# A change to a kernel

A Trainium2 kernel in Tile. Each change is traced through the code before it is run; then its result is given, and at the end why.

## The inputs

From the reference program:

~~~python
D_MODEL = 1024
BATCH = 1
SEQ = 256
DEPTH = 2
N_MIXERS = 4
D_FF = 2816
N_MOD = 9
EPS = 1e-6
Q_BLOCK = 128
GRID_W = 64
POOL_WINDOWS = (2, 4, 8, 16)
N_POOL = len(POOL_WINDOWS)
POOL_GROUP = D_MODEL // N_POOL
DIFF_HEADS = 8
DIFF_HEAD_DIM = D_MODEL // DIFF_HEADS // 2
DIFF_V_DIM = 2 * DIFF_HEAD_DIM
ROPE_THETA = 500000.0
ROT_DIM = DIFF_HEAD_DIM // 4
GQA_HEADS = 8
GQA_KV_HEADS = 2
GQA_HEAD_DIM = D_MODEL // GQA_HEADS
GQA_GROUP = GQA_HEADS // GQA_KV_HEADS
GQA_Q_DIM = GQA_HEADS * GQA_HEAD_DIM
GQA_KV_DIM = GQA_KV_HEADS * GQA_HEAD_DIM
AXIAL_THETA = 10000.0
AXIAL_DIM = GQA_HEAD_DIM // 2
CONV_WIDTH = 3
kernel_name = "hybrid_interleaved_adaln_encoder"
_drawn_inputs = setup_inputs
def setup_inputs(seed: int = 0) -> dict:
    key = jax.random.key(seed)
    ks = jax.random.split(key, 24)
    def nrm(k, shape, scale):
        return jax.random.normal(k, shape, jnp.float32) * scale
    D = D_MODEL
    return {
        "x": nrm(ks[0], (BATCH, SEQ, D), 1.0),
        "c": nrm(ks[1], (BATCH, D), 1.0),
        "mod_w": nrm(ks[2], (DEPTH, D, N_MOD * D), 0.5 * D ** -0.5),
        "mod_b": nrm(ks[3], (DEPTH, N_MOD * D), 0.02),
        "norm_g": 1.0 + nrm(ks[4], (DEPTH, 3, D), 0.1),
        "ffn_w_gu": nrm(ks[5], (DEPTH, 2, D, 2 * D_FF), D ** -0.5),
        "ffn_w_down": nrm(ks[6], (DEPTH, 2, D_FF, D), D_FF ** -0.5),
        "pool_w": nrm(ks[7], (N_POOL, POOL_GROUP, POOL_GROUP), POOL_GROUP ** -0.5),
        "pool_scale": 1.0 + nrm(ks[8], (D,), 0.1),
        "diff_w_qkv": nrm(ks[9], (D, 3 * D), D ** -0.5),
        "diff_lambda": nrm(ks[10], (4, DIFF_HEAD_DIM), 0.1),
        "diff_subln_g": 1.0 + nrm(ks[11], (DIFF_V_DIM,), 0.1),
        "diff_w_o": nrm(ks[12], (D, D), D ** -0.5),
        "gqa_w_qkv": nrm(ks[13], (D, GQA_Q_DIM + 2 * GQA_KV_DIM), D ** -0.5),
        "gqa_q_norm_g": 1.0 + nrm(ks[14], (GQA_HEAD_DIM,), 0.1),
        "gqa_k_norm_g": 1.0 + nrm(ks[15], (GQA_HEAD_DIM,), 0.1),
        "gqa_w_o": nrm(ks[16], (D, D), D ** -0.5),
        "conv_w_in": nrm(ks[17], (D, 3 * D), D ** -0.5),
        "conv_w": nrm(ks[18], (CONV_WIDTH, D), CONV_WIDTH ** -0.5),
        "conv_w_out": nrm(ks[19], (D, D), D ** -0.5),
        "final_g": 1.0 + nrm(ks[20], (D,), 0.1),
    }
def setup_inputs(seed=0):
    import zlib
    import numpy as np
    out = dict(_drawn_inputs(seed))
    spreads = {}
    factors = {'diff_lambda': 2.956, 'diff_subln_g': 2.836}
    for name, (base, spread) in spreads.items():
        noise = np.random.default_rng([zlib.crc32(name.encode()), seed]).standard_normal(out[name].shape)
        drawn = base * np.exp(spread * noise) if base else spread * noise
        out[name] = __import__('jax').numpy.asarray(drawn.astype(out[name].dtype))
    for name, factor in factors.items():
        out[name] = (out[name] * factor).astype(out[name].dtype)
    return out
~~~

## The kernel

This version passes the check below. Lines that stand in the diff are not repeated here, as marked.

~~~python
import math
from contextlib import ExitStack
import numpy as np
import concourse.bass as bass
import concourse.tile as tile
from concourse import mybir
from concourse.masks import make_identity
# ... lines 8 to 13 stand in the diff
P = 128
D = 1024
KD = D // P
T = 256
NT = T // P
DFF = 2816
KF = DFF // P
EPS = 1e-6
HEADS = 8
# ... lines 23 to 28 stand in the diff
    for g, win in enumerate(WINDOWS):
        lo = np.clip(t - win // 2, 0, T)
        hi = np.clip(t + win // 2, 0, T)
        for i in range(T):
            pool[g, lo[i]:hi[i], i] = 1.0 / (hi[i] - lo[i])
            pool[g, i, i] -= 1.0
    pool = pool.astype(np.float32).reshape(len(WINDOWS) * T, T)
    rot = 16
    inv = (np.float32(1.0) / np.float32(500000.0) ** (np.arange(0, rot, 2, dtype=np.float32) / np.float32(rot))).astype(np.float32)
    ang = (t.astype(np.float32)[None, :] * inv[:, None]).astype(np.float32)
    cos, sin = np.cos(ang), np.sin(ang)
    ct = np.ones((P, T), np.float32)
    st = np.zeros((P, T), np.float32)
    for o in (0, 64):
        ct[o:o + 8], ct[o + 8:o + 16] = cos, cos
        st[o:o + 8], st[o + 8:o + 16] = -sin, sin
    rope = np.stack([ct, st], axis=1)
    return {"k_pool": pool, "k_rope": np.ascontiguousarray(rope)}
@with_exitstack
def trunk(ctx: ExitStack, tc: tile.TileContext, x, c, mod_w, mod_b, norm_g, w_gu, w_down, pool_w, pool_scale,
          w_qkv, diff_lambda, subln_g, w_o, final_g, k_pool, k_rope, out):
# ... lines 50 to 61 stand in the diff
        return f"{s}_{uid[0]}"
# ... lines 63 to 79 stand in the diff
    hh = const([P, KD, T], "hh", F32R)
# ... lines 81 to 88 stand in the diff
         ("pscale", pool_scale.rearrange("(k p) -> k p", p=P), 8)],
        [("modb1", mod_b[1].rearrange("(k p) -> k p", p=P), 72),
         ("ng1", norm_g[1].rearrange("n (k p) -> (n k) p", p=P), 24),
         ("fg", final_g.rearrange("(k p) -> k p", p=P), 8),
# ... lines 93 to 148 stand in the diff
        elif p % 3 == 1:
            a = const([P, KD], f"A{i}{p}")
            V.scalar_tensor_tensor(a, m, 1.0, vec[f"ng{i}"][:, (p // 3) * 8:(p // 3) * 8 + 8], ALU.add, ALU.mult)
            vecs["A", i, p // 3] = a
        else:
            g = const([P, KD], f"G{i}{p}")
            if p // 3 != 1:
                V.tensor_scalar(g, m, 0.5, None, ALU.mult)
            elif i == 0:
                V.tensor_tensor(g, m, vec["pscale"], ALU.mult)
# ... lines 159 to 189 stand in the diff
            V.tensor_tensor(lo, src, hi.bitcast(F32), ALU.subtract)
        else:
# ... lines 192 to 212 stand in the diff
        for q in range(NT):
            PE.matmul(pt[:, q:q + 1], acc[:, q * P:(q + 1) * P], ones[:, 0:1], start=True, stop=True)
# ... lines 215 to 252 stand in the diff
        return t
    def ffn(i, s, ndef, nxt, parts_up, parts_down):
        n3 = 0 if s == 0 else 2
        if ndef:
# ... lines 257 to 276 stand in the diff
                    S.activation(sg, tg, AF.Silu, bias=cg)
                    cu = shift_of(pu)
                    tu = t1k()
# ... lines 280 to 322 stand in the diff
                pt = psum()
# ... lines 324 to 403 stand in the diff
        for q in range(NT):
            for k in range(NT):
                s_ = slice(k * T + q * P, k * T + (q + 1) * P)
                vi = u * 2 + k
# ... lines 408 to 496 stand in the diff
            pt, pn = psum(), psum()
            for k in range(4):
                j = half * 4 + k
                PE.transpose(pt[:, k * P:(k + 1) * P], xin[q][:, j * P:(j + 1) * P], ident)
                PE.transpose(pn[:, k * P:(k + 1) * P], xin[q][:, D + j * P:D + (j + 1) * P], ident)
            V.tensor_copy(xT[:, half * 4:half * 4 + 4, q * P:(q + 1) * P], pt.rearrange("p (k t) -> p k t", k=4))
            for k in range(4):
                j = half * 4 + k
                t = t1k(P)
# ... lines 506 to 517 stand in the diff
        for half in range(2):
            pt = psum()
            for k in range(4):
                j = half * 4 + k
                if q == 0:
                    S.activation(xT[:, j, :], xT[:, j, :], AF.Copy, scale=vec["fg"][:, j:j + 1])
                PE.transpose(pt[:, k * P:(k + 1) * P], xT[:, j, q * P:(q + 1) * P], ident)
            V.tensor_scalar(ot[:, half * 512:(half + 1) * 512], pt, rc[:, q:q + 1], None, ALU.mult)
        nc.sync.dma_start(out[0, q * P:(q + 1) * P, :], ot[:, :D])
_INS = ["x", "c", "mod_w", "mod_b", "norm_g", "ffn_w_gu", "ffn_w_down", "pool_w", "pool_scale", "diff_w_qkv",
        "diff_lambda", "diff_subln_g", "diff_w_o", "final_g"]
_OUTS = [((1, T, D), "float32")]
def kernel(**inputs):
    import concourse.bacc as _bacc
    from concourse.bass_utils import run_bass_kernel_spmd as _run
    nc = _bacc.Bacc("TRN2", target_bir_lowering=False, num_devices=1)
    feeds = {n: np.ascontiguousarray(inputs[n]) for n in _INS}
    feeds.update(shape_constants())
    arrays, args = {}, []
    for name, a in feeds.items():
        arrays[f"in_{name}_dram"] = a
        args.append(nc.dram_tensor(f"in_{name}_dram", a.shape, mybir.dt.from_np(a.dtype), kind="ExternalInput").ap())
    for i, (shape, dtype) in enumerate(_OUTS):
        args.append(nc.dram_tensor(f"out_{i}_dram", shape, mybir.dt.from_np(np.dtype(dtype)), kind="ExternalOutput").ap())
    with tile.TileContext(nc) as tc:
        trunk(tc, *args)
    r = _run(nc, [arrays], core_ids=[0])
    return r.results[0]["out_0_dram"]
~~~

## The check

Each version is built for the chip and then run in the instruction-level simulator with its race detector on. The run must end, and the outputs must be finite and agree with the reference within bounds. A version can fail by a data race, a semaphore race, a deadlock, NaN or inf, wrong values, a read of memory that it has not written, or a refusal by the build. The simulator fills memory that was never written with NaN and refuses most reads of bytes that still belong to an earlier tile. Tile gives a tile its slot at its first write; tiles of one tag take their slots in the order in which the code first writes them, while other ready work may be reordered; a deadlock over slots is found when the kernel is built.

## Change 1, to the kernel above

~~~diff
--- before.py
+++ after.py
@@ -8,6 +8,7 @@
 from concourse._compat import with_exitstack
 F32 = mybir.dt.float32
 F32R = mybir.dt.float32r
+I32 = mybir.dt.int32
 AF = mybir.ActivationFunctionType
 ALU = mybir.AluOpType
 AX = mybir.AxisListType
@@ -23,6 +24,10 @@
 WINDOWS = (2, 4, 8, 16)
 LAM_INIT = 0.8 - 0.6 * math.exp(-0.3)
 UW = 256
+RAW_BUFS = 4
+SPLIT_BUFS = 7
+LOOKAHEAD = 2
+U_BUFS = 9
 def shape_constants():
     t = np.arange(T)
     pool = np.zeros((len(WINDOWS), T, T), np.float64)
@@ -50,12 +55,11 @@
     nc = tc.nc
     V, S, PE = nc.vector, nc.scalar, nc.tensor
     cpool = ctx.enter_context(tc.tile_pool(name="cpool", bufs=1))
-    rawp = ctx.enter_context(tc.tile_pool(name="rawp", bufs=4))
-    hip = ctx.enter_context(tc.tile_pool(name="hip", bufs=3))
-    lop = ctx.enter_context(tc.tile_pool(name="lop", bufs=3))
+    rawp = ctx.enter_context(tc.tile_pool(name="rawp", bufs=RAW_BUFS))
+    hip = ctx.enter_context(tc.tile_pool(name="hip", bufs=SPLIT_BUFS))
+    lop = ctx.enter_context(tc.tile_pool(name="lop", bufs=SPLIT_BUFS))
     tmp = ctx.enter_context(tc.tile_pool(name="tmp", bufs=2))
-    ps = ctx.enter_context(tc.tile_pool(name="ps", bufs=6, space=bass.MemoryType.PSUM))
-    pss = ctx.enter_context(tc.tile_pool(name="pss", bufs=2, space=bass.MemoryType.PSUM))
+    ps = ctx.enter_context(tc.tile_pool(name="ps", bufs=4, space=bass.MemoryType.PSUM))
     uid = [0]
     def nm(s):
         uid[0] += 1
@@ -63,17 +67,25 @@
     def const(shape, name, dt=F32):
         return cpool.tile(shape, dt, tag=name, name=name)
     def psum():
-        return ps.tile([P, 512], F32, tag="mm", name=nm("mm"))
+        return ps.tile([P, 512], F32, tag="mm", name=nm("mm"), bufs=4)
+    def psum2():
+        return ps.tile([P, 512], F32, tag="hd", name=nm("hd"), bufs=2)
     def psmall():
-        return pss.tile([P, 512], F32, tag="st", name=nm("st"))
+        return ps.tile([P, 512], F32, tag="st", name=nm("st"), bufs=2)
     def t1k(n=T, tag="t", bufs=8):
         return tmp.tile([P, n], F32, tag=tag, name=nm(tag), bufs=bufs)
-    def tiny(n):
-        return tmp.tile([P, n], F32, tag="tiny", name=nm("tiny"), bufs=12)
+    def tiny(n, dt=F32):
+        return tmp.tile([P, n], dt, tag="tiny", name=nm("tiny"), bufs=12)
+    def col(v):
+        return v.rearrange("p (k o) -> p k o", o=1)
     ident = const([P, P], "ident")
     make_identity(nc, ident)
     ones = const([P, P], "ones")
     V.memset(ones, 1.0)
+    sel = const([P, 4], "sel")
+    V.memset(sel, 0.0)
+    for q in range(4):
+        V.memset(sel[q * 32:(q + 1) * 32, q:q + 1], 1.0 / 32)
     xT = const([P, KD, T], "xT")
     xh = const([P, KD, T + 2], "xh", F32R)
     xl = const([P, KD, T], "xl", F32R)
@@ -81,8 +93,6 @@
     hl = const([P, KD, T], "hl", F32R)
     ah = const([P, KF, T], "ah", F32R)
     al = const([P, KF, T], "al", F32R)
-    rows = [const([P, P], "rowsA"), const([P, P], "rowsB")]
-    vT = [const([P, P], "vTA"), const([P, P], "vTB")]
     layout = [
         [("c", c.rearrange("o (k p) -> (o k) p", p=P), 8), ("modb0", mod_b[0].rearrange("(k p) -> k p", p=P), 72),
          ("ng0", norm_g[0].rearrange("n (k p) -> (n k) p", p=P), 24),
@@ -93,56 +103,31 @@
          ("subln", subln_g.rearrange("(o p) -> o p", o=1), 1)],
     ]
     vec = {}
-    for r, t, items in zip(rows, vT, layout):
+    def load_vectors(n):
+        r = t1k(P)
+        t = const([P, P], f"vT{n}")
         o = 0
-        for name, src, n in items:
-            nc.sync.dma_start(r[o:o + n, :], src)
-            vec[name] = t[:, o:o + n]
-            o += n
+        for name, src, cnt in layout[n]:
+            nc.scalar.dma_start(r[o:o + cnt, :], src)
+            vec[name] = t[:, o:o + cnt]
+            o += cnt
         pt = psmall()
         PE.transpose(pt[:, :o], r[:o, :], ident[:o, :o])
         V.tensor_copy(t[:, :o], pt[:, :o])
+    load_vectors(0)
     cact = const([P, KD], "cact")
     S.activation(cact, vec["c"], AF.Silu)
     cwide = const([P, KD, 32], "cwide")
-    V.tensor_copy(cwide, cact.rearrange("p (k o) -> p k o", o=1).broadcast_to([P, KD, 32]))
-    sel = const([P, 1], "sel")
-    V.memset(sel, 1.0 / 32)
+    V.tensor_copy(cwide, col(cact).broadcast_to([P, KD, 32]))
     mod = [const([P, 72], "mod0"), const([P, 72], "mod1")]
-    def gemv_load(i, col, q):
+    vecs = {}
+    def gemv_load(i, p, hf, q):
         raw = rawp.tile([P, 2048], F32, tag="raw", name=nm("raw"))
         rv = raw.rearrange("p (k f) -> p k f", k=4)
-        nc.sync.dma_start(rv, mod_w[i, q * 512:(q + 1) * 512, col:col + 512].rearrange("(k p) f -> p k f", p=P))
+        c0 = p * D + hf * 512
+        nc.sync.dma_start(rv, mod_w[i, q * 512:(q + 1) * 512, c0:c0 + 512].rearrange("(k p) f -> p k f", p=P))
         return rv
-    def gemv_half(i, col, on_pe):
-        acc = tmp.tile([P, 512], F32, tag="gacc", name=nm("gacc"), bufs=2)
-        if on_pe:
-            pt = psmall()
-        for q in range(2):
-            rv = gemv_load(i, col, q)
-            for k in range(4):
-                kk = q * 4 + k
-                if on_pe:
-                    PE.matmul(pt[k * 32:(k + 1) * 32, :], cwide[:, kk, :], rv[:, k, :], start=(q == 0), stop=(q == 1),
-                              skip_group_check=True, tile_position=(0, k * 32))
-                elif kk == 0:
-                    V.tensor_scalar(acc, rv[:, k, :], cact[:, 0:1], None, ALU.mult)
-                else:
-                    V.scalar_tensor_tensor(acc, rv[:, k, :], cact[:, kk:kk + 1], acc, ALU.mult, ALU.add)
-            if q == 0:
-                yield
-        if on_pe:
-            S.activation(acc, pt, AF.Copy)
-        pt = psmall()
-        for m in range(4):
-            PE.matmul(pt[:, m:m + 1], acc[:, m * P:(m + 1) * P], sel if on_pe else ones[:, 0:1], start=True, stop=True)
-        c0 = col // P
-        V.tensor_tensor(mod[i][:, c0:c0 + 4], pt[:, 0:4], vec[f"modb{i}"][:, c0:c0 + 4], ALU.add)
-        yield
-    vecs = {}
-    def gemv_part(i, p, on_pe=False):
-        for hf in range(2):
-            yield from gemv_half(i, p * D + hf * 512, on_pe)
+    def mod_done(i, p):
         m = mod[i][:, p * 8:(p + 1) * 8]
         if p % 3 == 0:
             vecs["sh", i, p // 3] = m
@@ -159,31 +144,118 @@
             else:
                 V.tensor_copy(g, m)
             vecs["G", i, p // 3] = g
+    def gemv_pe(i, p):
+        for hf in range(2):
+            pt = psmall()
+            for q in range(2):
+                rv = gemv_load(i, p, hf, q)
+                for k in range(4):
+                    PE.matmul(pt[k * 32:(k + 1) * 32, :], cwide[:, q * 4 + k, :], rv[:, k, :], start=(q == 0),
+                              stop=(q == 1), skip_group_check=True, tile_position=(0, k * 32))
+            row = t1k(512, "u", U_BUFS)
+            S.activation(row, pt, AF.Copy)
+            pt = psmall()
+            for m in range(4):
+                PE.matmul(pt[:, m * 4:(m + 1) * 4], row[:, m * P:(m + 1) * P], sel, start=True, stop=True)
+            c0 = p * 8 + hf * 4
+            t = tiny(4)
+            V.tensor_reduce(t, pt[:, 0:16].rearrange("p (m q) -> p m q", q=4), AX.X, ALU.add)
+            V.tensor_tensor(mod[i][:, c0:c0 + 4], t, vec[f"modb{i}"][:, c0:c0 + 4], ALU.add)
+        mod_done(i, p)
+    def gemv_steps(parts):
+        n = 2 * len(parts)
+        acc_ = [t1k(512, "u", U_BUFS) for _ in range(n)]
+        for h in range(n):
+            i, p = parts[h // 2]
+            a = acc_[h]
+            for q in range(2):
+                rv = gemv_load(i, p, h % 2, q)
+                for k in range(4):
+                    kk = q * 4 + k
+                    if kk == 0:
+                        V.tensor_scalar(a, rv[:, k, :], cact[:, 0:1], None, ALU.mult)
+                    else:
+                        V.scalar_tensor_tensor(a, rv[:, k, :], cact[:, kk:kk + 1], a, ALU.mult, ALU.add)
+                if h < n - 1 or q == 0:
+                    yield
+        pt = psmall()
+        for h in range(n):
+            PE.matmul(pt[h * 32:(h + 1) * 32, :], ones[:, 0:32], acc_[h], start=True, stop=True,
+                      skip_group_check=True, tile_position=(0, h * 32))
+        row = t1k(512, "u", U_BUFS)
+        S.activation(row[:n * 32, :], pt[:n * 32, :], AF.Copy)
+        pt = psmall()
+        for m in range(4):
+            PE.matmul(pt[:, m * n:(m + 1) * n], row[:n * 32, m * P:(m + 1) * P], sel[:n * 32, :n], start=True, stop=True)
+        pv = pt[:, :4 * n].rearrange("p (m q) -> p q m", q=n)
+        for e, (i, p) in enumerate(parts):
+            V.tensor_tensor(mod[i][:, p * 8:(p + 1) * 8].rearrange("p (q m) -> p q m", q=2), pv[:, 2 * e:2 * e + 2, :],
+                            vec[f"modb{i}"][:, p * 8:(p + 1) * 8].rearrange("p (q m) -> p q m", q=2), ALU.add)
+            mod_done(i, p)
+        yield
     class Background:
-        def __init__(self, parts, ticks):
-            self.steps = [g for i, p in parts for g in [gemv_part(i, p)] for _ in range(4)]
-            self.n, self.done, self.t, self.ticks = len(self.steps), 0, 0, ticks
+        def __init__(self, parts, ticks, skip=0):
+            self.steps = [g for n in range(0, len(parts), 2) for g in [gemv_steps(parts[n:n + 2])]
+                          for _ in range(4 * len(parts[n:n + 2]))]
+            self.n, self.done, self.t, self.ticks, self.skip = len(self.steps), 0, 0, ticks - skip, skip
         def tick(self):
+            if self.skip:
+                self.skip -= 1
+                return
             self.t += 1
             while self.done * self.ticks < self.n * self.t:
                 next(self.steps[self.done])
                 self.done += 1
-                if self.done % 4 == 0:
-                    for _ in self.steps[self.done - 1]:
-                        pass
-    def unit(src, nk=KD):
+    def split_unit(src, nk, by_k):
         raw = rawp.tile([P, 2048], F32, tag="raw", name=nm("raw"))
-        hi = hip.tile([P, 2048], F32R, tag="hi", name=nm("hi"))
-        lo = lop.tile([P, 2048], F32R, tag="lo", name=nm("lo"))
-        n = nk * UW
-        nc.sync.dma_start(raw[:, :n].rearrange("p (k f) -> p k f", k=nk), src.rearrange("(k p) f -> p k f", p=P))
-        S.activation(hi[:, :n], raw[:, :n], AF.Copy)
-        V.tensor_tensor(lo[:, :n], raw[:, :n], hi[:, :n].bitcast(F32), ALU.subtract)
-        return (hi[:, :n].rearrange("p (k f) -> p k f", k=nk), lo[:, :n].rearrange("p (k f) -> p k f", k=nk))
-    def prod3(o, lh, ll, rh, rl, start, stop, ext=None):
-        PE.matmul(o if ext is None else ext, lh, rh, start=start, stop=False)
-        PE.matmul(o, lh, rl if ext is None else rl, start=False, stop=False)
-        PE.matmul(o if ext is None else ext, ll, rh, start=False, stop=stop)
+        rv = raw[:, :nk * UW].rearrange("p (k f) -> p k f", k=nk)
+        nc.sync.dma_start(rv, src.rearrange("(k p) f -> p k f", p=P))
+        halves = []
+        for m in range(2):
+            part = rv[:, m * nk // 2:(m + 1) * nk // 2, :] if by_k else rv[:, :, m * P:(m + 1) * P]
+            hi = hip.tile([P, 1024], F32R, tag="hi", name=nm("hi"))[:, :nk * P].rearrange("p (k f) -> p k f", k=part.shape[1])
+            lo = lop.tile([P, 1024], F32R, tag="lo", name=nm("lo"))[:, :nk * P].rearrange("p (k f) -> p k f", k=part.shape[1])
+            S.activation(hi, part, AF.Copy)
+            V.tensor_tensor(lo, part, hi.bitcast(F32), ALU.subtract)
+            halves.append((hi, lo))
+        return halves
+    DOWN_K = [(0, 8), (8, 16), (16, 22)]
+    def ffn_sources(i, s):
+        for j in range(KF // 2):
+            yield w_gu[i, s, :, j * UW:(j + 1) * UW], KD, False
+            yield w_gu[i, s, :, DFF + j * UW:DFF + (j + 1) * UW], KD, False
+        for dp in range(D // UW):
+            for k0, k1 in DOWN_K:
+                yield w_down[i, s, k0 * P:k1 * P, dp * UW:(dp + 1) * UW], k1 - k0, False
+    QKV_ORDER = [("q", 0), ("k", 0), ("v", 0), ("q", 1), ("k", 1), ("v", 1), ("q", 2), ("k", 2), ("q", 3), ("k", 3),
+                 ("v", 2), ("v", 3)]
+    def sources():
+        yield from ffn_sources(0, 0)
+        yield pool_w.rearrange("g c e -> (g c) e"), KD, True
+        yield k_pool, KD, True
+        yield from ffn_sources(0, 1)
+        yield from ffn_sources(1, 0)
+        for n, u in QKV_ORDER:
+            c0 = "qkv".index(n) * D + u * UW
+            yield w_qkv[:, c0:c0 + UW], KD, n == "v"
+        for dp in range(D // UW):
+            yield w_o[:, dp * UW:(dp + 1) * UW], KD, False
+        yield from ffn_sources(1, 1)
+    srcs = sources()
+    ahead = []
+    def prefetch(n):
+        while len(ahead) < n:
+            nxt = next(srcs, None)
+            if nxt is None:
+                return
+            ahead.append(split_unit(*nxt))
+    def unit():
+        prefetch(LOOKAHEAD + 1)
+        return ahead.pop(0)
+    def prod3(o, lh, ll, rh, rl, start, stop):
+        PE.matmul(o, lh, rh, start=start, stop=False)
+        PE.matmul(o, lh, rl, start=False, stop=False)
+        PE.matmul(o, ll, rh, start=False, stop=stop)
     def split_into(hi, lo, src, scale=None):
         if scale is None:
             S.activation(hi, src, AF.Copy)
@@ -192,21 +264,29 @@
             S.activation(hi, src, AF.Copy, scale=scale)
             V.scalar_tensor_tensor(lo, src, scale, hi.bitcast(F32), ALU.mult, ALU.subtract)
     acc = const([P, T], "acc")
-    def rsqrt_(y, v):
-        n = v.shape[-1]
-        y0 = t1k(n) if n == T else tiny(n)
-        S.activation(y0, v, AF.Abs_reciprocal_sqrt)
-        t = t1k(n) if n == T else tiny(n)
+    def newton(y, y0, v, t):
         V.tensor_tensor(t, y0, y0, ALU.mult)
         V.scalar_tensor_tensor(t, t, -0.5, v, ALU.mult, ALU.mult)
         V.scalar_tensor_tensor(y, t, 1.5, y0, ALU.add, ALU.mult)
+    def rsqrt_small(y, v):
+        n = v.shape[-1]
+        yi = tiny(n, I32)
+        V.tensor_scalar(yi, v.bitcast(I32), 1, None, ALU.logical_shift_right)
+        V.tensor_scalar(yi, yi, -1.0, float(0x5F3759DF), ALU.mult, ALU.add)
+        t = tiny(n)
+        y0 = yi.bitcast(F32)
+        newton(y, y0, v, t)
+        newton(y, y, v, t)
+        newton(y, y, v, t)
     def rstd_rows():
         pt = psmall()
         PE.matmul(pt[:, :T], ones, acc, start=True, stop=True)
         v = t1k()
         V.tensor_scalar(v, pt[:, :T], 1.0 / D, EPS, ALU.mult, ALU.add)
         y = tmp.tile([P, T], F32, tag="rstd", name=nm("rstd"), bufs=1)
-        rsqrt_(y, v)
+        y0 = t1k()
+        S.activation(y0, v, AF.Abs_reciprocal_sqrt)
+        newton(y, y0, v, t1k())
         return y
     def rstd_cols():
         pt = psmall()
@@ -215,38 +295,40 @@
         v = tiny(NT)
         V.tensor_scalar(v, pt[:, :NT], 1.0 / D, EPS, ALU.mult, ALU.add)
         y = tmp.tile([P, NT], F32, tag="rstdc", name=nm("rstdc"), bufs=2)
-        rsqrt_(y, v)
+        rsqrt_small(y, v)
         return y
-    def residual(j, psrc, g, a=None):
-        V.scalar_tensor_tensor(xT[:, j, :], psrc, g[:, j:j + 1], xT[:, j, :], ALU.mult, ALU.add)
-        if a is not None:
-            split_into(xh[:, j, :T], xl[:, j, :], xT[:, j, :], a[:, j:j + 1])
-        if j == 0:
-            S.activation(acc, xT[:, j, :], AF.Square)
-        else:
-            sq = t1k()
-            S.activation(sq, xT[:, j, :], AF.Square)
-            V.tensor_tensor(acc, acc, sq, ALU.add)
+    def residual(js, psrcs, g, a=None):
+        for j, psrc in zip(js, psrcs):
+            V.scalar_tensor_tensor(xT[:, j, :], psrc, g[:, j:j + 1], xT[:, j, :], ALU.mult, ALU.add)
+            if a is not None:
+                split_into(xh[:, j, :T], xl[:, j, :], xT[:, j, :], a[:, j:j + 1])
+    def squares(js):
+        for j in js:
+            if j == 0:
+                S.activation(acc, xT[:, j, :], AF.Square)
+            else:
+                sq = t1k()
+                S.activation(sq, xT[:, j, :], AF.Square)
+                V.tensor_tensor(acc, acc, sq, ALU.add)
     def shift_cols(b):
-        S.activation(xh[:, :, T:T + 1], b.rearrange("p (k o) -> p k o", o=1), AF.Copy)
-        V.tensor_tensor(xh[:, :, T + 1:T + 2], b.rearrange("p (k o) -> p k o", o=1),
-                        xh[:, :, T:T + 1].bitcast(F32), ALU.subtract)
-    def normalise(rstd, a, b):
-        for j in range(KD):
+        S.activation(xh[:, :, T:T + 1], col(b), AF.Copy)
+        V.tensor_tensor(xh[:, :, T + 1:T + 2], col(b), xh[:, :, T:T + 1].bitcast(F32), ALU.subtract)
+    def normalise(js, rstd, a, b):
+        for j in js:
             t = t1k()
             V.scalar_tensor_tensor(t, xT[:, j, :], a[:, j:j + 1], rstd, ALU.mult, ALU.mult)
             S.activation(hh[:, j, :], t, AF.Identity, bias=b[:, j:j + 1])
             V.scalar_tensor_tensor(hl[:, j, :], t, b[:, j:j + 1], hh[:, j, :].bitcast(F32), ALU.add, ALU.subtract)
-    def mm_deferred(o, w, cs):
+    def mm_deferred(o, w):
         hi, lo = w
         for k in range(KD):
-            PE.matmul(o[:, :T + 2], hi[:, k, cs], xh[:, k, :], start=(k == 0), stop=False)
-            PE.matmul(o[:, :T], hi[:, k, cs], xl[:, k, :], start=False, stop=False)
-            PE.matmul(o[:, :T + 2], lo[:, k, cs], xh[:, k, :], start=False, stop=(k == KD - 1))
-    def mm_h(o, w, cs):
+            PE.matmul(o[:, :T + 2], hi[:, k, :], xh[:, k, :], start=(k == 0), stop=False)
+            PE.matmul(o[:, :T], hi[:, k, :], xl[:, k, :], start=False, stop=False)
+            PE.matmul(o[:, :T + 2], lo[:, k, :], xh[:, k, :], start=False, stop=(k == KD - 1))
+    def mm_h(o, w):
         hi, lo = w
         for k in range(KD):
-            prod3(o[:, :T], hi[:, k, cs], lo[:, k, cs], hh[:, k, :], hl[:, k, :], k == 0, k == KD - 1)
+            prod3(o[:, :T], hi[:, k, :], lo[:, k, :], hh[:, k, :], hl[:, k, :], k == 0, k == KD - 1)
     def shift_of(o):
         t = tiny(1)
         V.tensor_reduce(t, o[:, T:T + 2], AX.X, ALU.add)
@@ -257,20 +339,19 @@
             b = vecs["sh", i, n3]
             shift_cols(b)
             rstd = rstd_rows()
-            normalise(rstd, vecs["A", i, n3], b)
-        back = Background(parts_up, KF // 2)
+        back = Background(parts_up, KF // 2, ndef)
         for j in range(KF // 2):
-            wg = unit(w_gu[i, s, :, j * UW:(j + 1) * UW])
-            wu = unit(w_gu[i, s, :, DFF + j * UW:DFF + (j + 1) * UW])
+            wg = unit()
+            wu = unit()
             for m in range(2):
                 f = 2 * j + m
-                cs = slice(m * P, (m + 1) * P)
-                pg, pu = psum(), psum()
+                alloc = psum2 if f % 3 == 2 else psum
+                pg, pu = alloc(), alloc()
                 sg = t1k()
                 a = t1k()
                 if j < ndef:
-                    mm_deferred(pg, wg, cs)
-                    mm_deferred(pu, wu, cs)
+                    mm_deferred(pg, wg[m])
+                    mm_deferred(pu, wu[m])
                     cg = shift_of(pg)
                     tg = t1k()
                     V.tensor_tensor(tg, pg[:, :T], rstd, ALU.mult)
@@ -280,43 +361,47 @@
                     V.tensor_tensor(tu, pu[:, :T], rstd, ALU.mult)
                     V.scalar_tensor_tensor(a, tu, cu, sg, ALU.add, ALU.mult)
                 else:
-                    mm_h(pg, wg, cs)
+                    mm_h(pg, wg[m])
                     S.activation(sg, pg[:, :T], AF.Silu)
-                    mm_h(pu, wu, cs)
+                    mm_h(pu, wu[m])
                     V.tensor_tensor(a, pu[:, :T], sg, ALU.mult)
                 split_into(ah[:, f, :], al[:, f, :], a)
+                if j < ndef:
+                    n = KD // (2 * ndef)
+                    normalise(range(f * n, f * n + n), rstd, vecs["A", i, n3], b)
             back.tick()
         back = Background(parts_down, 12)
         g = vecs["G", i, n3]
         a = vecs[nxt] if nxt else None
-        kus = [(0, 8), (8, 16), (16, 22)]
         for dp in range(D // UW):
-            po = [psum(), psum()]
-            for k0, k1 in kus:
-                w = unit(w_down[i, s, k0 * P:k1 * P, dp * UW:(dp + 1) * UW], k1 - k0)
+            alloc = psum2 if dp == 2 else psum
+            po = [alloc(), alloc()]
+            for k0, k1 in DOWN_K:
+                w = unit()
                 for m in range(2):
-                    cs = slice(m * P, (m + 1) * P)
+                    hi, lo = w[m]
                     for k in range(k0, k1):
-                        prod3(po[m][:, :T], w[0][:, k - k0, cs], w[1][:, k - k0, cs], ah[:, k, :], al[:, k, :],
+                        prod3(po[m][:, :T], hi[:, k - k0, :], lo[:, k - k0, :], ah[:, k, :], al[:, k, :],
                               k == 0, k == KF - 1)
                 back.tick()
-            for m in range(2):
-                residual(2 * dp + m, po[m][:, :T], g, a)
+            js = (2 * dp, 2 * dp + 1)
+            residual(js, [o[:, :T] for o in po], g, a)
+            squares(js)
     def pool_mixer(nxt):
         b = vecs["sh", 0, 1]
-        pw = unit(pool_w.rearrange("g c e -> (g c) e"))
-        pm = unit(k_pool)
-        bb = b.rearrange("p (k o) -> p k o", o=1).broadcast_to([P, KD, P])
+        pw = unit()
+        pm = unit()
+        bb = col(b).broadcast_to([P, KD, P])
         S.activation(hh[:, :, 0:P], bb, AF.Copy)
         V.tensor_tensor(hl[:, :, 0:P], bb, hh[:, :, 0:P].bitcast(F32), ALU.subtract)
-        cbs = [t1k(512, "u", 6) for _ in range(2)]
-        cb = [cbs[g // 2][:, (g % 2) * UW:(g % 2 + 1) * UW] for g in range(4)]
+        cbt = [t1k(512, "u", U_BUFS) for _ in range(2)]
+        cb = [cbt[g // 2][:, (g % 2) * UW:(g % 2 + 1) * UW] for g in range(4)]
         for g in range(4):
             pt = psum()
             for k in range(2):
                 kk = 2 * g + k
-                prod3(pt[:, :UW], hh[:, kk, 0:P], hl[:, kk, 0:P], pw[0][:, kk, :], pw[1][:, kk, :], k == 0, k == 1)
-            V.tensor_copy(cb[g], pt[:, :UW])
+                prod3(pt[:, :UW], hh[:, kk, 0:P], hl[:, kk, 0:P], pw[kk // 4][0][:, kk % 4, :], pw[kk // 4][1][:, kk % 4, :], k == 0, k == 1)
+            S.activation(cb[g], pt[:, :UW], AF.Copy)
         rstd = rstd_cols()
         for g in range(4):
             for q in range(NT):
@@ -324,80 +409,81 @@
                 for k in range(2):
                     kk = 2 * g + k
                     prod3(pt[:, :UW], xh[:, kk, q * P:(q + 1) * P], xl[:, kk, q * P:(q + 1) * P],
-                          pw[0][:, kk, :], pw[1][:, kk, :], k == 0, k == 1)
+                          pw[kk // 4][0][:, kk % 4, :], pw[kk // 4][1][:, kk % 4, :], k == 0, k == 1)
                 z = t1k()
                 V.scalar_tensor_tensor(z, pt[:, :UW], rstd[:, q:q + 1], cb[g], ALU.mult, ALU.add)
                 split_into(ah[:, 2 * g + q, :], al[:, 2 * g + q, :], z)
         for g in range(4):
             for m in range(2):
-                pt = psum()
+                pt = psum2()
                 for q in range(NT):
                     prod3(pt[:, :T], ah[:, 2 * g + q, m * P:(m + 1) * P], al[:, 2 * g + q, m * P:(m + 1) * P],
-                          pm[0][:, 2 * g + q, :], pm[1][:, 2 * g + q, :], q == 0, q == NT - 1)
-                residual(2 * g + m, pt[:, :T], vecs["G", 0, 1], vecs[nxt])
+                          pm[g // 2][0][:, 2 * (g % 2) + q, :], pm[g // 2][1][:, 2 * (g % 2) + q, :], q == 0, q == NT - 1)
+                residual([2 * g + m], [pt[:, :T]], vecs["G", 0, 1], vecs[nxt])
+        squares(range(KD))
     rope = const([P, 2, T], "rope")
     nlam = const([P, 1], "nlam")
     subs = const([P, 1], "subs")
     def attention_consts():
-        nc.sync.dma_start(rope, k_rope)
+        nc.scalar.dma_start(rope, k_rope)
         lt = t1k()
-        nc.sync.dma_start(lt, diff_lambda.rearrange("a b -> (a b)").rearrange("(o n) -> o n", o=1).broadcast_to([P, 256]))
-        pr = t1k(128)
+        nc.scalar.dma_start(lt, diff_lambda.rearrange("a b -> (a b)").rearrange("(o n) -> o n", o=1).broadcast_to([P, 256]))
+        pr = t1k(P).rearrange("p (a c) -> p a c", a=2)
         lv = lt.rearrange("p (a b c) -> p a b c", a=2, b=2)
-        V.tensor_tensor(pr.rearrange("p (a c) -> p a c", a=2), lv[:, :, 0, :], lv[:, :, 1, :], ALU.mult)
+        V.tensor_tensor(pr, lv[:, :, 0, :], lv[:, :, 1, :], ALU.mult)
         s2 = tiny(2)
-        V.tensor_reduce(s2, pr.rearrange("p (a c) -> p a c", a=2), AX.X, ALU.add)
+        V.tensor_reduce(s2, pr, AX.X, ALU.add)
         e2 = tiny(2)
         S.activation(e2, s2, AF.Exp)
         V.scalar_tensor_tensor(nlam, e2[:, 1:2], -LAM_INIT, e2[:, 0:1], ALU.add, ALU.subtract)
         V.tensor_scalar(subs, vec["subln"], 1.0 - LAM_INIT, None, ALU.mult)
     SWAP = list(range(8, 16)) + list(range(0, 8)) + list(range(16, 32))
-    def rope_split(qk, b):
-        f = "p a t -> p (a t)"
-        sw = t1k(512, "u", 6)
-        V.stream_shuffle(sw, qk.rearrange(f), SWAP)
-        t = t1k(512, "u", 6)
+    F = "p a t -> p (a t)"
+    def head_weights(h, wk):
+        qk = wk.rearrange("p (a t) -> p a t", a=2)
+        sw = t1k(512, "u", U_BUFS)
+        t = t1k(512, "u", U_BUFS)
         tv, sv = t.rearrange("p (a t) -> p a t", a=2), sw.rearrange("p (a t) -> p a t", a=2)
+        V.stream_shuffle(sw, wk, SWAP)
         V.tensor_tensor(tv, qk, rope[:, 0:1, :].broadcast_to([P, 2, T]), ALU.mult)
         V.tensor_tensor(sv, sv, rope[:, 1:2, :].broadcast_to([P, 2, T]), ALU.mult)
         V.tensor_tensor(t, t, sw, ALU.add)
-        s0 = 16 + 2 * (b % 2)
-        h, l = ah[:, s0:s0 + 2, :], al[:, s0:s0 + 2, :]
-        split_into(h.rearrange(f), l.rearrange(f), t)
-        return h, l
-    def head(h, qk):
-        qh, ql = rope_split(qk, h)
-        sc = [psum(), psum()]
+        s0 = 2 * (h % 4)
+        qh, ql = xh[:, s0:s0 + 2, :T], xl[:, s0:s0 + 2, :]
+        split_into(qh, ql, tv)
+        sc = [psum2(), psum2()]
         mx = tiny(4)
         for c2 in range(2):
             pr = slice(c2 * 64, c2 * 64 + 64)
             for q in range(NT):
-                o = sc[c2][:, q * T:(q + 1) * T]
                 qs = slice(q * P, (q + 1) * P)
-                prod3(o, qh[pr, 0, qs], ql[pr, 0, qs], qh[pr, 1, :], ql[pr, 1, :], True, True)
-            V.tensor_reduce(mx[:, 2 * c2:2 * c2 + 2], sc[c2].rearrange("p (q t) -> p q t", q=2), AX.X, ALU.max)
-        V.tensor_scalar(mx, mx, -0.125, None, ALU.mult)
+                prod3(sc[c2][:, q * T:(q + 1) * T], qh[pr, 0, qs], ql[pr, 0, qs], qh[pr, 1, :], ql[pr, 1, :], True, True)
+            V.tensor_reduce(mx[:, 2 * c2:2 * c2 + 2], sc[c2].rearrange("p (q t) -> p q t", q=2), AX.X, ALU.max, negate=True)
         den = tiny(4)
-        pe = [t1k(512, "u", 6) for _ in range(2)]
+        pe = [t1k(512, "u", U_BUFS) for _ in range(2)]
         for c2 in range(2):
             for q in range(NT):
                 j = 2 * c2 + q
                 S.activation(pe[c2][:, q * T:(q + 1) * T], sc[c2][:, q * T:(q + 1) * T], AF.Exp,
-                             bias=mx[:, j:j + 1], scale=0.125, accum_out=den[:, j:j + 1])
+                             bias=mx[:, j:j + 1], accum_out=den[:, j:j + 1])
         r = tiny(4)
         V.reciprocal(r, den)
         V.tensor_scalar(r[:, 2:4], r[:, 2:4], nlam, None, ALU.mult)
-        pt = psum()
-        a = t1k(512, "u", 6)
+        pt = psmall()
+        a = t1k(512, "u", U_BUFS)
         for q in range(NT):
             sl = slice(q * T, (q + 1) * T)
             S.activation(a[:, sl], pe[1][:, sl], AF.Copy, scale=r[:, 2 + q:3 + q])
             V.scalar_tensor_tensor(a[:, sl], pe[0][:, sl], r[:, q:q + 1], a[:, sl], ALU.mult, ALU.add)
             for k in range(NT):
                 PE.transpose(pt[:, k * T + q * P:k * T + (q + 1) * P], a[:, q * T + k * P:q * T + (k + 1) * P], ident)
-        ath, atl = (b_[:, 20:22, :].rearrange("p a t -> p (a t)") for b_ in (ah, al))
+        s0 = 16 + 2 * (h % 3)
+        ath, atl = (b_[:, s0:s0 + 2, :].rearrange(F) for b_ in (ah, al))
         split_into(ath, atl, pt)
-        po = psum()
+        return ath, atl
+    def head_values(h, at):
+        ath, atl = at
+        po = psmall()
         ss = tiny(2)
         o = t1k()
         u, e0 = h // 2, (h % 2) * P
@@ -408,89 +494,95 @@
                 prod3(po[:, q * P:(q + 1) * P], ath[:, s_], atl[:, s_], ah[:, vi, e0:e0 + P], al[:, vi, e0:e0 + P],
                       k == 0, k == NT - 1)
         for q in range(NT):
-            j_ = t1k(P, "junk", 1)
-            S.activation(j_, po[:, q * P:(q + 1) * P], AF.Square, accum_out=ss[:, q:q + 1])
+            S.activation(o[:, q * P:(q + 1) * P], po[:, q * P:(q + 1) * P], AF.Square, accum_out=ss[:, q:q + 1])
         v = tiny(2)
         V.tensor_scalar(v, ss, 1.0 / P, EPS, ALU.mult, ALU.add)
-        ln = tiny(2)
-        S.activation(ln, v, AF.Ln)
-        y0 = tiny(2)
-        S.activation(y0, ln, AF.Exp, scale=-0.5)
-        t = tiny(2)
         y = tiny(2)
-        V.tensor_tensor(t, y0, y0, ALU.mult)
-        V.scalar_tensor_tensor(t, t, -0.5, v, ALU.mult, ALU.mult)
-        V.scalar_tensor_tensor(y, t, 1.5, y0, ALU.add, ALU.mult)
-        pt2 = psmall()
+        rsqrt_small(y, v)
+        pt = psmall()
+        o = t1k()
         for q in range(NT):
             S.activation(o[:, q * P:(q + 1) * P], po[:, q * P:(q + 1) * P], AF.Copy, scale=y[:, q:q + 1])
-            PE.transpose(pt2[:, q * P:(q + 1) * P], o[:, q * P:(q + 1) * P], ident)
-        split_into(ah[:, 8 + h, :], al[:, 8 + h, :], pt2[:, :T], subs)
+            PE.transpose(pt[:, q * P:(q + 1) * P], o[:, q * P:(q + 1) * P], ident)
+        split_into(ah[:, 8 + h, :], al[:, 8 + h, :], pt[:, :T], subs)
     def attention(nxt):
         b = vecs["sh", 1, 1]
         shift_cols(b)
         rstd = rstd_rows()
-        normalise(rstd, vecs["A", 1, 1], b)
         attention_consts()
-        qks = {}
-        def qk_units(u):
-            for w_, base in ((0, 0), (1, D)):
-                w = unit(w_qkv[:, base + u * UW:base + (u + 1) * UW])
-                for m in range(2):
-                    h = 2 * u + m
-                    if w_ == 0:
-                        qks[h] = tmp.tile([P, 2, T], F32, tag="qk", name=nm("qk"), bufs=3)
-                    o = psum()
-                    if u == 0:
-                        mm_deferred(o, w, slice(m * P, (m + 1) * P))
-                        cc = shift_of(o)
-                        t = t1k()
-                        V.tensor_tensor(t, o[:, :T], rstd, ALU.mult)
-                        S.activation(qks[h][:, w_, :], t, AF.Identity, bias=cc)
-                    else:
-                        mm_h(o, w, slice(m * P, (m + 1) * P))
-                        S.activation(qks[h][:, w_, :], o[:, :T], AF.Copy)
+        work = {}
+        def qk_unit(n, u):
+            w = unit()
+            for m in range(2):
+                h = 2 * u + m
+                if n == 0:
+                    work[h] = t1k(512, "u", U_BUFS)
+                dst = work[h][:, n * T:(n + 1) * T]
+                o = psum()
+                scale = 0.125 if n == 0 else 1.0
+                if u == 0:
+                    mm_deferred(o, w[m])
+                    cc = shift_of(o)
+                    t = t1k()
+                    V.tensor_tensor(t, o[:, :T], rstd, ALU.mult)
+                    V.tensor_scalar(dst, t, cc, scale, ALU.add, ALU.mult)
+                else:
+                    mm_h(o, w[m])
+                    S.activation(dst, o[:, :T], AF.Copy, scale=scale)
         def v_unit(u):
-            w = unit(w_qkv[:, 2 * D + u * UW:2 * D + (u + 1) * UW])
+            w = unit()
             for q in range(NT):
                 o = psum()
                 qs = slice(q * P, (q + 1) * P)
                 for k in range(KD):
-                    prod3(o[:, :UW], hh[:, k, qs], hl[:, k, qs], w[0][:, k, :], w[1][:, k, :], k == 0, k == KD - 1)
+                    prod3(o[:, :UW], hh[:, k, qs], hl[:, k, qs], w[k // 4][0][:, k % 4, :], w[k // 4][1][:, k % 4, :],
+                          k == 0, k == KD - 1)
                 split_into(ah[:, u * 2 + q, :], al[:, u * 2 + q, :], o[:, :UW])
-        qk_units(0)
-        v_unit(0)
-        for u in range(4):
-            if u < 3:
-                v_unit(u + 1)
-            head(2 * u, qks[2 * u])
-            head(2 * u + 1, qks[2 * u + 1])
-            if u < 3:
-                qk_units(u + 1)
-        for dp in range(4):
-            w = unit(w_o[:, dp * UW:(dp + 1) * UW])
+        ats = {}
+        def weights(u):
+            for h in (2 * u, 2 * u + 1):
+                ats[h] = head_weights(h, work[h])
+        def values(u):
+            for h in (2 * u, 2 * u + 1):
+                head_values(h, ats.pop(h))
+        for n, u in QKV_ORDER:
+            if n == "v":
+                v_unit(u)
+            else:
+                qk_unit("qk".index(n), u)
+            if (n, u) == ("k", 0):
+                normalise(range(KD), rstd, vecs["A", 1, 1], b)
+            if n == "k" and u < 3:
+                weights(u)
+            if n == "v":
+                values(u)
+            if (n, u) == ("v", 2):
+                weights(3)
+        for dp in range(D // UW):
+            w = unit()
+            os_ = []
             for m in range(2):
                 o = psum()
                 for k in range(KD):
-                    cs = slice(m * P, (m + 1) * P)
-                    prod3(o[:, :T], w[0][:, k, cs], w[1][:, k, cs], ah[:, 8 + k, :], al[:, 8 + k, :], k == 0, k == KD - 1)
-                residual(2 * dp + m, o[:, :T], vecs["G", 1, 1], vecs[nxt])
-    for _ in gemv_part(0, 1, True):
-        pass
+                    prod3(o[:, :T], w[m][0][:, k, :], w[m][1][:, k, :], ah[:, 8 + k, :], al[:, 8 + k, :], k == 0, k == KD - 1)
+                os_.append(o[:, :T])
+            js = (2 * dp, 2 * dp + 1)
+            residual(js, os_, vecs["G", 1, 1], vecs[nxt])
+            squares(js)
     xin = []
+    gemv_pe(0, 1)
     for q in range(NT):
         raw = rawp.tile([P, 2048], F32, tag="raw", name=nm("raw"))
         nc.sync.dma_start(raw[:, :D], x[0, q * P:(q + 1) * P, :])
         xin.append(raw)
-    for _ in gemv_part(0, 0, True):
-        pass
+    gemv_pe(0, 0)
     ss = tiny(2)
     for q in range(NT):
         S.activation(xin[q][:, D:], xin[q][:, :D], AF.Square, accum_out=ss[:, q:q + 1])
     v = tiny(2)
     V.tensor_scalar(v, ss, 1.0 / D, EPS, ALU.mult, ALU.add)
     r0 = tmp.tile([P, NT], F32, tag="rstdc", name=nm("rstdc"), bufs=2)
-    rsqrt_(r0, v)
+    rsqrt_small(r0, v)
     for q in range(NT):
         S.activation(xin[q][:, D:], xin[q][:, :D], AF.Copy, scale=r0[:, q:q + 1])
         for half in range(2):
@@ -506,12 +598,13 @@
                 a, b = vecs["A", 0, 0], vecs["sh", 0, 0]
                 V.tensor_scalar(t, pn[:, k * P:(k + 1) * P], a[:, j:j + 1], b[:, j:j + 1], ALU.mult, ALU.add)
                 split_into(hh[:, j, q * P:(q + 1) * P], hl[:, j, q * P:(q + 1) * P], t)
-    ffn(0, 0, 0, ("A", 0, 1), [(0, 2), (0, 4), (0, 3)], [(0, 5), (0, 7), (0, 6)])
+    load_vectors(1)
+    ffn(0, 0, 0, ("A", 0, 1), [(0, 2), (0, 4), (0, 3), (0, 5)], [(0, 7), (0, 6)])
     pool_mixer(("A", 0, 2))
-    ffn(0, 1, 2, ("A", 1, 0), [(0, 8), (1, 1), (1, 0)], [(1, 2), (1, 4)])
-    ffn(1, 0, 2, ("A", 1, 1), [(1, 3), (1, 5)], [(1, 7), (1, 6)])
+    ffn(0, 1, 2, ("A", 1, 0), [(0, 8), (1, 1)], [(1, 0), (1, 4)])
+    ffn(1, 0, 2, ("A", 1, 1), [(1, 2), (1, 3), (1, 5), (1, 7)], [(1, 6), (1, 8)])
     attention(("A", 1, 2))
-    ffn(1, 1, 2, None, [(1, 8)], [])
+    ffn(1, 1, 2, None, [], [])
     rc = rstd_cols()
     for q in range(NT):
         ot = rawp.tile([P, 2048], F32, tag="raw", name=nm("raw"))
~~~

### Trace

**Step 1. Hunks in order.**
- Constants: `RAW_BUFS` 4, `SPLIT_BUFS` 7, `LOOKAHEAD` 2, `U_BUFS` 9 and `I32`.
- Pools: `hi`/`lo` become 7 tiles of 1024 columns. PSUM becomes one pool with tags mm 4, hd 2, st 2.
- `sel` grows to [P,4]. `load_vectors(n)` replaces the load loop and uses a `t` tile and the scalar DMA queue.
- gemv splits into `gemv_pe` and `gemv_steps`, with tag `u` accumulators. `Background` gains `skip`.
- `split_unit`, `sources`, `prefetch` and `unit` run weight loading ahead.
- `rsqrt_small` works on integer bits. `residual`/`squares` split; `normalise` takes a range.
- ffn, pool, attention and the driver are reordered. q/k parts move into `xh`/`xl`, and `at` slots rotate in `ah`/`al`.

**Step 2. Does PSUM fit?** Every call names its own bufs: 4+2+2 = 8 banks of 512 fp32. That is exactly eight.

**Step 3. Does SBUF fit?** Bytes per partition:
- hi+lo 2·7·4096 = 57344; raw 32768; u 9·2048 = 18432; t 8192. Sum 116736.
- rstd 1024, rstdc 64, tiny 12·32 = 384; ident, ones, sel 1056. Sum 119264.
- xT 8192, xh 8·258·4 = 8256, xl, hh, hl 24576, ah+al 45056. Sum 205344.
- vT 1024, cact 32, cwide 1024, mod 576, acc 1024, rope 2048, nlam/subs 64, A and G 384. Sum 211520.

The Trainium skill's SBUF page leaves about 208 KiB = 212992 after the DMA scratch. The margin is 1472 bytes, so it fits narrowly.

**Step 4. Can the `hi` slots deadlock?** First `wg = unit()` splits units 0..2, which is hi #1..#6. `wu = unit()` splits unit 3, which writes #7 and #8, with 7 slots. #8 needs #1 released, whose last reader is `mm_h(pg, wg[0])`, later in the code. That matmul needs only `hh`/`hl`, hi/lo #1 and a free mm bank. It needs nothing from #8 or a later hi tile, so the scheduler can issue it while #8 waits. In a middle trip the previous pair is already consumed and the count is again 8 against the current `wg[0]`.

The hardest spot is `pw = unit(); pm = unit()`. Hi #8 there (half 1 of the next wu) needs `pw[0]`, which is read through both the `cb` loop and the z loop for g 0 and 1. Those need mm evacuations by `S.activation(cb[g]...)` and `V.scalar_tensor_tensor(z, ...)`, neither of which writes a hi tile. `rstd_cols` uses st. No cycle. `v_unit` pops one unit with two ahead: 6 tiles.

**Step 5. Can raw slots close a cycle with the gemv?** A stalled unit raw waits on matmuls about two units away. Those wait on bank evacuations, and the residuals need `G`, whose gemv raws come earlier. At j=10 two down units hold raws while two slots roll for the last gemv steps. The up matmuls that free hi slots do not read `G`. Early on, two `xin` tiles leave two rolling for `gemv_pe(0, 0)`. No loop forms.

**Step 6. Generator counts.** n = 2·parts halves give 2n−1 yields in the loop and one final yield, 4·parts in all, matching `range(4 * len(...))`. For ffn(0,0), 16 steps over 11 ticks; at t=11 done=16. With ndef 2, two ticks are skipped and 9 remain, so done=n at the last. Empty parts give 0<0, false.

**Step 7. Is every `vecs` entry made before use?**
- ffn(0,0): sh, A from `gemv_pe`; G (0,2) and A 0,1 (0,4) in its up phase. Pool: (0,3), (0,5), then A 0,2 (0,7), sh (0,6) from down.
- ffn(0,1): G (0,8), A 1,0 (1,1) up; (1,0), (1,4) down.
- ffn(1,0): (1,2), nxt A 1,1 ready; (1,3), (1,5), (1,7) up; (1,6), (1,8) down.
- The rest use these. `load_vectors(1)` precedes the first `modb1` and `ng1` read.

**Step 8. gemv arithmetic.** `ones[:, 0:32]` puts half h's sum on 32 rows of quadrant h. `sel[:n*32, :n]` averages each quadrant into column m·n+h. `pv[:, 2e:2e+2, :]` reads [P,2,4] as half, block, which matches `(q m)`. For n=2, 64 rows of pt, row and sel are written and read. The start flags lie in separate quadrants, which the PSUM page calls independent on trn2. In `gemv_pe` 16 columns reduce over q to four. Right.

**Step 9. Source order.** up g,u; down dp,k; pool_w, k_pool; QKV_ORDER; w_o: consumed in the yielded order. The nk=6 unit uses `[:, :768]` with k=6. `pm[g // 2]`, index 2(g%2)+q, equals row block 2g+q. The by_k units index kk//4, kk%4.

**Step 10. Is `xh` overwritten while needed?** `head_weights` writes xh/xl blocks 0..7. The deferred readers are q0 and k0, emitted before `weights(0)`; later q and k units take `mm_h`, and the v units read `hh` and `hl`. The next full xh write is the w_o residual, after all heads. Tile orders the write-after-read.

**Step 11. Attention order and slots.** weights(0) follows k0, values(0) follows v0; weights(3) follows q3 and k3, values(3) follows v3. `at` slots 16..21 by h%3 differ for two adjacent heads. V occupies 0..7 and outputs 8..15. Tag u: two work tiles plus sw, t, two pe, a = 7 of 9. Tag st: po and one pt live, 2 of 2; the next po needs only earlier reads.

**Step 12. Scores.** q carries 0.125 in both branches: `(t+cc)*scale` and the Copy scale. The bias is the negated maximum via `negate=True`, so exp(s−max) matches the old form.

**Step 13. `rsqrt_small`.** The shift writes int32; the vector pages say shift mode passes raw bits, with the immediate a raw pattern, and the code passes integer 1. Whether the builder encodes it so is not printed. The second op runs in fp32; rounding near 2^30 costs about 64 units, a relative error near 2^-17. The start error of 3.4% goes to 0.2%, 5e-6, then rounding level. `newton(y, y, v, t)` reads y before its in-place write. `yi` has its own bytes and is written before the bitcast read.

**Step 14. ffn normalise pieces.** n=2; f=0..3 cover blocks 0..7 before j=2 calls `mm_h`. The new deferred matmuls read only xh, xl. `squares` starts at j==0, which writes acc whole. The Square output into `o` is written, never read.

**Step 15. Weighing.** No fault follows from the printed lines. The riskiest access is hi #8 in `unit()`, emitted ahead of the matmul freeing its slot. It is closed by `mm_h(pg, wg[m])` needing only tile #1. Remaining doubt lies in the 1472-byte margin and the integer shift. The forecast is a pass.

Verdict before the run: it passes the check (chance of passing: 83 in 100).

### Result

The version passed the check.

## Why change 1 passed

A near version was refused by the build:

~~~text
ValueError: Not enough space for pool "tmp" with 33.4375 kb per partition, max_allocated=0 in MemoryType.SB. There was 28.71875 kb per partition left
  Pool allocated at kernel.py:61
  line 636, in kernel: trunk(tc, *args)
~~~

From that version to this one:

~~~diff
--- before.py
+++ after.py
@@ -28,5 +28,5 @@
 SPLIT_BUFS = 7
 LOOKAHEAD = 2
-U_BUFS = 8
+U_BUFS = 9
 def shape_constants():
     t = np.arange(T)
@@ -517,5 +517,5 @@
                 h = 2 * u + m
                 if n == 0:
-                    work[h] = t1k(512, "qk", 4)
+                    work[h] = t1k(512, "u", U_BUFS)
                 dst = work[h][:, n * T:(n + 1) * T]
                 o = psum()
~~~

The tightest place is SBUF space. The change replaces three `hi` and three `lo` tiles of 8192 bytes by seven of each of 4096 bytes, 8192 bytes more in all, and `tmp` must fit in what is left. The line that keeps it right is `work[h] = t1k(512, "u", U_BUFS)`: the q/k work tiles share the `u` slots instead of owning a tag.

The near version had `t1k(512, "qk", 4)` with `U_BUFS = 8`. Its `tmp` was u 16 KiB, qk 8, t 8, rstd 1, tiny 0.375 (twelve 32-byte slots) and rstdc 0.0625, which is the message's 33.4375 KiB against 28.71875 left: 4.71875 KiB too much. In this version qk is gone and u is 18 KiB, so `tmp` is 27.4375 KiB and 1.28125 KiB (1312 bytes) stay free. The rule, that a pool must fit in the remaining bytes, comes from the message.

Sharing the tag needs enough slots. While `head_weights` runs, two `work` tiles, `sw`, `t`, two `pe` and `a` make seven of nine. No gemv step runs inside `attention`. Whether eight shared slots would also build was not run.

On a chip. No chip run of this version is shown, and a pass in the simulator leaves that open.

The trace in hindsight. The forecast was right. Step 3 decided it: it added up the pools and found a narrow fit, and its `tmp` share, 28096 bytes, is exactly 27.4375 KiB.

One step is false. Step 3, "The margin is 1472 bytes": the message gives 28.71875 KiB left for `tmp`, so the margin is 29408 − 28096 = 1312 bytes. The printed lines do not show where the other 160 bytes go. Step 15 repeats the 1472.

Step 11's "7 of 9" holds on recount. Step 15 ranked hi #8 above space, while the near version's failure is about space. Step 13 left the encoding of the integer shift open; the pass settles it for the simulator only.

To carry over. When a change deepens SBUF buffers close to the limit, total each pool in padded bytes. If a tag is folded into another to save space, count the tiles of the shared tag that are live at once.
